# A change to a kernel

A Trainium2 kernel in Tile for eight cores. Each change is traced through the code before it is run; then its result is given, and at the end why.

## The inputs

From the reference program:

~~~python
D_MODEL = 2048
BATCH = 1
SEQ = 256
DEPTH = 2
N_EVEN = (DEPTH + 1) // 2
N_ODD = DEPTH // 2
D_FF = 256 * ((8 * D_MODEL + 3 * 256 - 1) // (3 * 256))
A_WIDTH = D_MODEL
A_CHUNK = 128
A_GROUP = 128
A_HEADS = A_WIDTH // A_GROUP
B_HEAD_DIM = 64
B_WIDTH = D_MODEL
B_HEADS = B_WIDTH // B_HEAD_DIM
B_GROUPS = 4
B_HPG = B_HEADS // B_GROUPS
B_STATE = 128
B_CONV = 4
B_CHUNK = 128
B_CONV_CH = B_WIDTH + 2 * B_GROUPS * B_STATE
AB_IN = 2 * A_WIDTH + B_WIDTH + B_CONV_CH + B_HEADS
AB_MIX = A_WIDTH + B_WIDTH
ATT_HEAD_DIM = 128
N_ATT_HEADS = D_MODEL // ATT_HEAD_DIM
D_HEADS = N_ATT_HEADS // 4
C_HEADS = N_ATT_HEADS - D_HEADS
C_WIDTH = C_HEADS * ATT_HEAD_DIM
D_WIDTH = D_HEADS * ATT_HEAD_DIM
CD_IN = 3 * (C_WIDTH + D_WIDTH)
CD_MIX = C_WIDTH + D_WIDTH
C_QBLOCK = 128
MOBA_BLOCK = 256
MOBA_TOPK = 3
MOBA_QSUB = 32
kernel_name = "hybrid_gmlp_ssd_stickbreak_moba_block"
~~~

The reference program's inputs, by name, type and shape, before any split over the cores:

~~~text
x: bfloat16 [1, 256, 2048]
c: bfloat16 [1, 2048]
norm_mix_g: bfloat16 [2, 2048]
norm_ffn_g: bfloat16 [2, 2048]
ada_w: bfloat16 [2, 2048, 12288]
ada_b: bfloat16 [2, 12288]
ffn_w_gate: bfloat16 [2, 2048, 5632]
ffn_w_up: bfloat16 [2, 2048, 5632]
ffn_w_down: bfloat16 [2, 5632, 2048]
ab_w_in: bfloat16 [1, 2048, 9248]
ab_w_out: bfloat16 [1, 4096, 2048]
gm_ln_g: bfloat16 [1, 2048]
gm_ln_b: bfloat16 [1, 2048]
gm_w_s: bfloat16 [1, 16, 128, 128]
gm_b_s: bfloat16 [1, 16, 128]
ssd_conv_w: bfloat16 [1, 4, 3072]
ssd_conv_b: bfloat16 [1, 3072]
ssd_dt_bias: bfloat16 [1, 32]
ssd_a_log: bfloat16 [1, 32]
ssd_d: bfloat16 [1, 32]
ssd_norm_g: bfloat16 [1, 2048]
cd_w_in: bfloat16 [1, 2048, 6144]
cd_w_out: bfloat16 [1, 2048, 2048]
moba_q_norm_g: bfloat16 [1, 128]
moba_k_norm_g: bfloat16 [1, 128]
~~~

## The kernel

This version passes the check below. Parts that the changes do not touch are left out, as marked.

~~~python
import numpy as np
import concourse.bass as bass
from concourse import mybir
BF = mybir.dt.bfloat16
F32 = mybir.dt.float32
ALU = mybir.AluOpType
AF = mybir.ActivationFunctionType
AX = mybir.AxisListType
G8 = [list(range(8))]
AXES = ("core_a", "core_b", "hbm")
D = 2048
EPS = 1e-6
NEG_BIG = -1e30
NAD = 6
SCALE = 128 ** -0.5
def input_shard_spec():
    return {
        "ffn_w_gate": (None, None, AXES),
        "ffn_w_up": (None, None, AXES),
        "ffn_w_down": (None, AXES, None),
        "cd_w_out": (None, AXES, None),
        "gm_w_s": (None, AXES, None, None),
        "gm_b_s": (None, AXES, None),
        "ssd_dt_bias": (None, AXES),
        "ssd_a_log": (None, AXES),
        "ssd_d": (None, AXES),
        "x": (None, None, AXES),
        "norm_mix_g": (None, AXES),
        "norm_ffn_g": (None, AXES),
        "gm_ln_g": (None, AXES),
        "gm_ln_b": (None, AXES),
        "ssd_norm_g": (None, AXES),
    }
def kernel(tc, ins, outs):
    nc = tc.nc
    sp, act, dve, pe, pool_e = nc.sync, nc.scalar, nc.vector, nc.tensor, nc.gpsimd
    from contextlib import ExitStack
    es = ExitStack()
    with es:
        cst = es.enter_context(tc.sbuf_pool(name="cst", bufs=1))
        wp = es.enter_context(tc.sbuf_pool(name="wp", bufs=1))
        wk = es.enter_context(tc.sbuf_pool(name="wk", bufs=2))
        pmm = es.enter_context(tc.psum_pool(name="pmm", bufs=5))
        psm = es.enter_context(tc.psum_pool(name="psm", bufs=3))
        def C(name, shape, dt=F32):
            return cst.tile(shape, dt, name=name)
        ALIAS = {"nsq": "sq", "xb": "vn", "fin": "vn2", "lm": "xc", "e_t": "cvt", "spt": "sg", "w_t": "vT", "wtt": "vsq",
                 "qksq": "guT", "vraw": "szT", "qk": "yy", "yat": "ya", "yT": "sgt", "yzg": "sgt", "yz": "act",
                 "yb": "act", "sge": "yy", "xdt": "a2as", "vtk": "a2as", "ysq": "cvt", "yo": "cvt"}
        ONE = {"xc", "cvt", "vT", "vsq", "guT", "szT", "xtok", "cbm", "xdt", "xw", "Ssb", "yo", "ytok", "yT", "yz", "ysq", "yzg",
               "yb", "vtk", "vn2", "ya2", "zt", "vn"}
        def W(name, shape, dt=F32):
            tag = ALIAS.get(name, name)
            return wk.tile(shape, dt, name=name, tag=tag, bufs=1 if tag in ONE else 2)
        def MM(name):
            return pmm.tile([128, 512], F32, name=name, tag="mm")
        def SM(name, shape=(128, 512), dt=F32):
            return psm.tile(list(shape), dt, name=name, tag="sm")
        pid = sp.partition_id()
        sp256 = sp.snap(pid * 256)
        sp128g = sp.snap((pid // 2) * 128)
# ... lines 62 to 68 left out
        def wdma(out, in_, cost=0.8):
            i = sp.dma_start(out=out, in_=in_)
            tot = 0.0
            for j in range(len(last) - 1, -1, -1):
                tot += last[j][1]
                if tot >= 2.9:
                    tc.add_manual_dep(i.ins, last[j][0].ins.name,
                                      mybir.DependencyInfo(mybir.DependencyClass.Sync, mybir.DependencyReason.DATA),
                                      reason="pace")
                    break
            last.append((i, cost))
            for _ in range(1):
                if small:
                    small.pop(0)()
            return i
        def wa(name):
            return wp.tile([128, 2048], BF, name=name, tag="wa", bufs=14)
        def wd(name):
            return wp.tile([128, 2048], BF, name=name, tag="wd", bufs=NAD)
        def kview(w2d):
            return w2d.rearrange("(k p) n -> p k n", p=128)
        cT = C("cT", [16, 128], BF)
        act.dma_start(out=cT[:], in_=ins["c"].rearrange("o (k p) -> (o k) p", p=128))
        xt = C("xt", [128, 2, 256], BF)
        act.dma_start(out=xt[:], in_=ins["x"][0].rearrange("(h p) n -> p h n", p=128))
        V1 = C("V1", [16, 256], BF)
        act.dma_start(out=V1[12:14, :], in_=ins["norm_mix_g"][:, :])
        act.dma_start(out=V1[14:16, :], in_=ins["norm_ffn_g"][:, :])
        sp.dma_start(out=V1[0:12, :], in_=ins["ada_b"].rearrange("l (c d) -> (l c) d", c=6)[:, bass.ds(sp256, 256)])
        def later(out, in_):
            small.append(lambda: sp.dma_start(out=out, in_=in_))
        V2 = C("V2", [12, 256], BF)
        dve.memset(V2[:], 0.0)
        later(V2[0:1, :], ins["ssd_norm_g"][:, :])
        later(V2[1:5, :], ins["ssd_conv_w"][0][:, bass.ds(sp256, 256)])
        later(V2[11:12, 0:128], ins["moba_q_norm_g"][:, :])
        cbr = C("cbr", [1, 512], BF)
        later(cbr[:, 0:256], ins["ssd_conv_b"][:, bass.ds(sp256, 256)])
        for j in range(2):
            cs = slice(128 * j, 128 * j + 128)
            later(V2[6:10, cs], ins["ssd_conv_w"][0][:, bass.ds(sp128g + 2048 + 512 * j, 128)])
            later(cbr[:, 256 + 128 * j:384 + 128 * j], ins["ssd_conv_b"][:, bass.ds(sp128g + 2048 + 512 * j, 128)])
        later(V2[11:12, 128:256], ins["moba_k_norm_g"][:, :])
        h4 = C("h4", [128, 12], BF)
        later(h4[:, 0:4], ins["ssd_dt_bias"][:, :].broadcast_to([128, 4]))
        later(h4[:, 4:8], ins["ssd_a_log"][:, :].broadcast_to([128, 4]))
        later(h4[:, 8:12], ins["ssd_d"][:, :].broadcast_to([128, 4]))
        gws = C("gws", [128, 2, 128], BF)
        later(gws[:], ins["gm_w_s"][0].rearrange("h t s -> t h s"))
        lngb = C("lngb", [128, 2, 256], BF)
        later(lngb[:, 0, :], ins["gm_ln_g"][:, :].broadcast_to([128, 256]))
        later(lngb[:, 1, :], ins["gm_ln_b"][:, :].broadcast_to([128, 256]))
        bs = C("bs", [1, 256], BF)
        later(bs[:], ins["gm_b_s"][:, :, :].rearrange("o h t -> o (h t)"))
        tab = np.zeros((8, 8), np.float32)
        for r in range(8):
            s_ = 1.0 if r >= 6 else 0.0
            tab[r] = [s_, 1 - s_, -s_, -(1 - s_), s_ / 128, s_ * EPS + 1 - s_, 0, 0]
        seltab = nc.inline_tensor(tab, name="seltab")
        SEL = C("SEL", [128, 8])
        later(SEL[:], seltab[bass.ds(pid, 1), :].broadcast_to([128, 8]))
        ones_f = C("ones_f", [128, 128])
        dve.memset(ones_f[:], 1.0)
        id_f = C("id_f", [128, 128])
        pool_e.affine_select(out=id_f[:], in_=ones_f[:], pattern=[[-1, 128]], compare_op=ALU.is_equal,
                             fill=0.0, base=0, channel_multiplier=1)
        tri_f = C("tri_f", [128, 128])
        pool_e.affine_select(out=tri_f[:], in_=ones_f[:], pattern=[[1, 128]], compare_op=ALU.is_ge,
                             fill=0.0, base=0, channel_multiplier=-1)
        tri2 = C("tri2", [128, 128])
        pool_e.affine_select(out=tri2[:], in_=ones_f[:], pattern=[[-1, 128]], compare_op=ALU.is_ge,
                             fill=0.0, base=0, channel_multiplier=1)
        id_b = C("id_b", [128, 128], BF)
        tri_b = C("tri_b", [128, 128], BF)
        dve.tensor_copy(out=tri_b[:], in_=tri_f[:])
        dve.tensor_copy(out=id_b[:], in_=id_f[:])
        onec = C("onec", [128, 2], BF)
        dve.memset(onec[:], 1.0)
# ... lines 147 to 150 left out
        L = {}
        def kview(w2d):
            return w2d.rearrange("(k p) n -> p k n", p=128)
        def load256(src, off, name, alloc):
            t = []
            for q in range(2):
                w = alloc(name)
                v = w[:].rearrange("p (k n) -> p k n", k=8)
                for e in range(2):
                    wdma(v[:, 4 * e:4 * e + 4, :], src[:, 8 * q + 4 * e:8 * q + 4 * e + 4, bass.ds(off, 256)])
                t.append(w)
            return t
        def ada_load(l, c):
            L["ada", l, c] = load256(kview(ins["ada_w"][l]), sp256 + c * 2048, "ada", wd)
        def gu_load(l):
            t = []
            gv = kview(ins["ffn_w_gate"][l])
            uv = kview(ins["ffn_w_up"][l])
            for q in range(8):
                w = wp.tile([128, 2, 1408], BF, name="wg", tag="wg", bufs=8)
                wdma(w[:, :, 0:704], gv[:, 2 * q:2 * q + 2, :], 1.1)
                wdma(w[:, :, 704:1408], uv[:, 2 * q:2 * q + 2, :], 1.1)
                t.append(w)
            L["gu", l] = t
        def down_load(l):
            t = []
            for i in range(6):
                w = wa("wdn")
                if i == 0:
                    wdma(w[64:128, :], ins["ffn_w_down"][l][0:64, :])
                else:
                    wdma(w[:], ins["ffn_w_down"][l][128 * i - 64:128 * i + 64, :], 1.6)
                t.append(w)
            L["down", l] = t
# ... lines 185 to 202 left out
        for kt in range(4):
            w = wa("abo")
            off = (2048 if kt >= 2 else 0) + 128 * (kt % 2)
            wdma(w[:], ins["ab_w_out"][0][bass.ds(sp256 + off, 128), :], 1.6)
            L["about"].append(w)
        while small:
            small.pop(0)()
# ... lines 210 to 221 left out
        for i in range(2):
            w = wa("cdo")
            wdma(w[:], ins["cd_w_out"][0][128 * i:128 * i + 128, :], 1.6)
            L["cdout"].append(w)
        for c in (2, 4, 3):
            ada_load(1, c)
# ... lines 228 to 231 left out
        for h in range(2):
            ugf.append(C(f"ug{h}", [128, 8, 130]))
            ug.append(ugf[h][:].bitcast(BF))
            rd.append(C(f"rd{h}", [128, 8, 256], BF))
        lnx = [C("lnx", [128, 8, 4])]
        ybx = [C("ybx", [128, 8, 2])]
        cc = es.enter_context(tc.collective(replica_groups=G8, sems=22,
                                            shared_outs=[t_[:] for t_ in ugf + rd + lnx + ybx]))
        es.enter_context(tc.manual_schedule(engines={mybir.EngineType.PE, mybir.EngineType.Pool, mybir.EngineType.DVE,
                                                   mybir.EngineType.Activation}))
        sem_i = [0]
        def send(dst, src, **kw):
            s_ = cc.sems[sem_i[0]]
            sem_i[0] += 1
            inc = cc.remote_dma_broadcast_einops(dst, src, remote_sem=s_, **kw)
            cc.wait_inc(s_, inc, acquire=[dst])
        def weave(dense, *sides):
            sides = list(sides)
            for _ in dense:
                for g in list(sides):
                    if next(g, "end") == "end":
                        sides.remove(g)
        def drain(*gens):
            gens = list(gens)
            while gens:
                for g in list(gens):
                    if next(g, "end") == "end":
                        gens.remove(g)
        def seq(*gens):
            for g in gens:
                yield from g
        pc = SM("pc", [128, 512], BF)
        pe.transpose(pc[:, 0:16], cT[:], id_b[0:16, 0:16])
        cact = C("cact", [128, 16], BF)
        cth = C("cth", [128, 16])
        chf = C("chf", [128, 16])
        act.preload_act_table_set("gelu_apprx_tanh_and_others")
        act.activation(out=cth[:], in_=pc[:, 0:16], func=AF.Tanh, scale=0.5)
        dve.tensor_scalar(out=chf[:], in0=pc[:, 0:16], scalar1=0.5, scalar2=None, op0=ALU.mult)
        dve.scalar_tensor_tensor(out=cact[:], in0=cth[:], scalar=1.0, in1=chf[:], op0=ALU.add, op1=ALU.mult)
        vec1 = C("vec1", [128, 2, 16])
        pv = SM("pv", [128, 512], BF)
        for j in range(2):
            pe.transpose(pv[:, 16 * j:16 * j + 16], V1[:, 128 * j:128 * j + 128], id_b[0:16, 0:16])
        dve.tensor_copy(out=vec1[:], in_=pv[:, 0:32].rearrange("p (j n) -> p j n", j=2))
        xo = C("xo", [128, 2, 256])
        for h in range(2):
            px = SM("px", [128, 512], BF)
            for j in range(2):
                pe.transpose(px[:, 128 * j:128 * j + 128], xt[:, h, 128 * j:128 * j + 128], id_b[:])
            dve.tensor_copy(out=xo[:, :, 128 * h:128 * h + 128],
                            in_=px[:, 0:256].rearrange("p (j t) -> p j t", j=2))
        mods = C("mods", [128, 2, 6, 2])
        gsc = C("gsc", [128, 2, 2, 2])
        gate1 = C("gate1", [128, 2, 2, 2])
        def ada_mm(l, c):
            t = L["ada", l, c]
            ps = SM("pada")
            for j in range(2):
                for k in range(16):
                    pe.matmul(ps[:, j:j + 1], t[k // 8][:, (k % 8) * 256 + 128 * j:(k % 8) * 256 + 128 * j + 128],
                              cact[:, k:k + 1], start=(k == 0), stop=(k == 15))
                yield
            dve.tensor_tensor(out=mods[:, l, c, :].unsqueeze(2), in0=ps[:, 0:2].unsqueeze(2),
                              in1=vec1[:, :, 6 * l + c:6 * l + c + 1], op=ALU.add)
            w = 1 if c >= 3 else 0
            if c % 3 == 1:
                row = 12 + 2 * w + l
                dve.scalar_tensor_tensor(out=gsc[:, l, w, :].unsqueeze(2), in0=mods[:, l, c, :].unsqueeze(2), scalar=1.0,
                                         in1=vec1[:, :, row:row + 1], op0=ALU.add, op1=ALU.mult)
            elif c % 3 == 2:
                dve.tensor_scalar(out=gate1[:, l, w, :], in0=mods[:, l, c, :], scalar1=1.0, scalar2=None, op0=ALU.add)
        def norm_send(l, w, h):
            ts = slice(128 * h, 128 * h + 128)
            payf = W("pay", [128, 130])
            pay = payf[:].bitcast(BF)
            sq = W("nsq", [128, 2, 128], BF)
            dve.tensor_scalar(out=pay[:, 0:128], in0=xo[:, 0, ts], scalar1=gsc[:, l, w, 0:1], scalar2=None, op0=ALU.mult)
            act.activation(out=sq[:], in_=xo[:, :, ts], func=AF.Square)
            act.mul(out=pay[:, 129:257], in_=xo[:, 1, ts], mul=gsc[:, l, w, 1:2])
            for j in range(2):
                dve.tensor_copy(out=pay[:, 129 * j + 128:129 * j + 129], in_=mods[:, l, 3 * w, j:j + 1])
            yield
            ps = SM("pns")
            for j in range(2):
                pe.matmul(ps[:, 0:1], sq[:, j, :], onec[:, 0:1], start=(j == 0), stop=(j == 1))
            dve.tensor_copy(out=payf[:, 129:130], in_=ps[:, 0:1])
            send(ugf[h][:], payf[:], repeat="R p f -> S p R f")
        drain(ada_mm(0, 1))
        drain(ada_mm(0, 0))
        for h in range(2):
            drain(norm_send(0, 0, h))
        vec2 = C("vec2", [128, 2, 12])
        cdiag = C("cdiag", [128, 4, 4, 128], BF)
# ... lines 326 to 331 left out
        def mixer_consts():
            pv2 = SM("pv2", [128, 512], BF)
            for j in range(2):
                pe.transpose(pv2[:, 16 * j:16 * j + 12], V2[:, 128 * j:128 * j + 128], id_b[0:12, 0:12])
            dve.tensor_copy(out=vec2[:], in_=pv2[:, 0:32].rearrange("p (j n) -> p j n", j=2)[:, :, 0:12])
            for t in range(4):
                for k in range(4):
                    col = vec2[:, t, 1 + k:2 + k] if t < 2 else vec2[:, t - 2, 6 + k:7 + k]
                    dve.tensor_scalar(out=cdiag[:, t, k, :], in0=id_b[:], scalar1=col, scalar2=0.5, op0=ALU.mult,
                                      op1=ALU.mult)
        def mixer_consts2():
            for hd in range(4):
                dve.tensor_scalar(out=dskip[:, hd, :], in0=id_b[:], scalar1=h4f[:, 8 + hd:9 + hd], scalar2=None,
                                  op0=ALU.mult)
            pw = SM("pw", [128, 512], BF)
            for j in range(2):
                pe.transpose(pw[:, 128 * j:128 * j + 128], gws[:, j, :], id_b[:])
            for j in range(2):
                dve.tensor_tensor(out=wT[:, j, :], in0=pw[:, 128 * j:128 * j + 128], in1=tri_f[:], op=ALU.mult)
            yield
        NEGF = C("NEGF", [128, 256])
        gqk = C("gqk", [128, 1])
        def attn_consts():
            dve.memset(NEGF[:, 0:128], 0.0)
            dve.scalar_tensor_tensor(out=NEGF[:, 128:256], in0=id_f[:], scalar=SEL[:, 1:2], in1=tri2[:],
                                     op0=ALU.mult, op1=ALU.subtract)
            dve.tensor_scalar(out=NEGF[:, 128:256], in0=NEGF[:, 128:256], scalar1=1.0, scalar2=NEG_BIG,
                              op0=ALU.add, op1=ALU.mult)
            dve.tensor_tensor(out=gqk[:], in0=vec2[:, 0, 11:12], in1=vec2[:, 1, 11:12], op=ALU.mult)
            dve.tensor_scalar(out=gqk[:], in0=gqk[:], scalar1=SEL[:, 0:1], scalar2=SEL[:, 1:2], op0=ALU.mult, op1=ALU.add)
        def rsq_col(src_ap, n, scale, eps, name):
            t = W(name + "t", [128, n])
            dve.tensor_scalar(out=t[:], in0=src_ap, scalar1=scale, scalar2=eps, op0=ALU.mult, op1=ALU.add)
            r = W(name + "r", [128, n])
            pool_e.tensor_tensor(out=r[:], in0=t[:], in1=mhalf[:, 0:n], op=ALU.pow)
            return r
        def bc_diag(col):
            dg = W("dg", [128, 128])
            dve.tensor_scalar(out=dg[:], in0=id_f[:], scalar1=col, scalar2=None, op0=ALU.mult)
            return dg
        def bc_mm(dg):
            ps = SM("pbc")
            pe.matmul(ps[:, 0:128], ones_f[:], dg[:], start=True, stop=True)
            return ps
        def rs_begin(h):
            ss = W("nss", [128, 1])
            dve.tensor_reduce(out=ss[:], in_=ugf[h][:, :, 129:130].rearrange("p r o -> p (r o)"), axis=AX.X, op=ALU.add)
            r = rsq_col(ss[:], 1, 1.0 / D, EPS, "nr")
            return r, bc_diag(r[:])
        def rs_end(dg):
            ps = bc_mm(dg)
            bc = W("nbc", [128, 128])
            act.copy(out=bc[:], in_=ps[:, 0:128])
            return bc
        def mv(h, k, n=129):
            return ug[h][:, k // 2, 129 * (k % 2):129 * (k % 2) + n]
        def scaled(ps, n, bc):
            pv_ = ps[:, 0:129 * n].rearrange("p (n f) -> p n f", n=n)
            t = W("ev", [128, 3, 128])
            dve.tensor_tensor(out=t[:, 0:n, :], in0=pv_[:, :, 0:128], in1=bc[:].unsqueeze(1).broadcast_to([128, n, 128]),
                              op=ALU.mult)
            sh = W("evs", [128, 3])
            act.copy(out=sh[:, 0:n].unsqueeze(2), in_=pv_[:, :, 128:129])
            return t, sh
        def fin2(ps, bc, out, func=AF.Identity):
            t, sh = scaled(ps, 2, bc)
            for j in range(2):
                act.activation(out=out[:, j, :], in_=t[:, j, :], func=func, bias=sh[:, j:j + 1])
        def proj2(h, wt, name, out):
            ps = MM(name)
            for j in range(2):
                for k in range(16):
                    c0 = (k % 8) * 256 + 128 * j
                    pe.matmul(ps[:, 129 * j:129 * j + 129], wt[k // 8][:, c0:c0 + 128], mv(h, k),
                              start=(k == 0), stop=(k == 15))
                yield
            out.append(ps)
        def out_proj(h, kts, split):
            src = W("a2as", [128, 16, 128], BF)
            banks = [MM("po") for _ in range(4)]
            def mm(g, m, i):
                wt, mvv = kts[i]
                p0 = 64 if mvv.shape[0] == 64 else 0
                c0 = (4 * g + m) * 128
                pe.matmul(banks[g][:, 128 * m:128 * m + 128], wt[p0:128, c0:c0 + 128], mvv,
                          start=(i == 0 and (m == 0 or split == 0)), stop=(i == len(kts) - 1 and (m == 3 or split == 0)))
# ... lines 418 to 435 left out
        def resid(l, w, h):
            ps = SM("pred")
            for r in range(8):
                pe.matmul(ps[:, 0:256], id_b[:], rd[h][:, r, :], start=(r == 0), stop=(r == 7))
            ts = slice(128 * h, 128 * h + 128)
            for j in range(2):
                dve.scalar_tensor_tensor(out=xo[:, j, ts], in0=ps[:, 128 * j:128 * j + 128],
                                         scalar=gate1[:, l, w, j:j + 1], in1=xo[:, j, ts], op0=ALU.mult, op1=ALU.add)
            yield
        def chain(l, w, h, delay):
            for _ in range(delay):
                yield
            yield from resid(l, w, h)
            yield from norm_send(l + w, 1 - w, h)
        S = dict(r=[None] * 2, bc=[None] * 2)
        xraw = C("xraw", [128, 4, 259], BF)
        dve.memset(xraw[:, :, 0:3], 0.0)
        def need(d, *keys):
            while not all(k in d for k in keys):
                yield
        def ab_xs(h):
            S["r"][h], dg = rs_begin(h)
            o = []
            yield from proj2(h, L["xs"], "pxs", o)
            S["bc"][h] = rs_end(dg)
            fin2(o[0], S["bc"][h], xraw[:, 0:2, 3 + 128 * h:131 + 128 * h])
        def ab_bc(h):
            o = []
            yield from proj2(h, L["bc"], "pbc", o)
            fin2(o[0], S["bc"][h], xraw[:, 2:4, 3 + 128 * h:131 + 128 * h])
# ... lines 466 to 482 left out
        def hold(key, name):
            def f(h):
                S[key, h] = []
                yield from proj2(h, L[key], name, S[key, h])
            return f
        ab_v, ab_u = hold("v", "pv1"), hold("u", "pu")
        vT = W("vT", [128, 2, 2, 128], BF)
        vsq = W("vsq", [128, 2, 2, 128], BF)
        gu = W("guT", [128, 2, 2, 128], BF)
        sz = W("szT", [128, 2, 2, 128], BF)
        def ab_v_act():
            for h in range(2):
                fin2(S["v", h][0], S["bc"][h], vT[:, h], AF.Gelu_apprx_tanh)
            act.activation(out=vsq[:], in_=vT[:], func=AF.Square)
            S["vsq"] = True
            return
            yield
        def ab_u_act():
            for h in range(2):
                fin2(S["u", h][0], S["bc"][h], gu[:, h], AF.Gelu_apprx_tanh)
            S["gu"] = True
            return
            yield
        def ab_z(h):
            o = []
            yield from proj2(h, L["z"], "pz", o)
            zt = W("zt", [128, 2, 128])
            t, sh = scaled(o[0], 2, S["bc"][h])
            dve.tensor_tensor(out=t[:, 0:2, :], in0=t[:, 0:2, :], in1=sh[:, 0:2].unsqueeze(2).broadcast_to([128, 2, 128]),
                              op=ALU.add)
            act.activation(out=zt[:], in_=t[:, 0:2, :], func=AF.Tanh, scale=0.5)
            dve.scalar_tensor_tensor(out=sz[:, h], in0=zt[:], scalar=1.0, in1=t[:, 0:2, :], op0=ALU.add, op1=ALU.mult)
            S["sz", h] = True
        def ssd():
# ... lines 517 to 570 left out
            M = [None, None]
# ... lines 572 to 661 left out
        def gmlp():
# ... lines 663 to 711 left out
            S["ya"] = ya
        def ab_out(h):
            kts = [(L["about"][j], S["ya"][:, h, j, :]) for j in range(2)]
            kts += [(L["about"][2 + j], S["yb"][:, h, j, :]) for j in range(2)]
            yield from out_proj(h, kts, 2)
        acts = [None, None]
        GROUPS = ((0, 1, 2), (5, 6, 7), (3, 4), (8, 9, 10))
        def up_evac(h, tiles, ps, bc, sg, a):
            n = len(tiles)
            t, sh = scaled(ps, n, bc)
            for i, c in enumerate(tiles):
                if c <= 5:
                    act.activation(out=sg[64:128, c, :], in_=t[0:64, i, :], func=AF.Silu, bias=sh[0:64, i:i + 1])
                if c <= 4:
                    act.activation(out=sg[0:64, c + 1, :], in_=t[64:128, i, :], func=AF.Silu, bias=sh[64:128, i:i + 1])
                if c >= 5:
                    p0 = 64 if c == 5 else 0
                    dve.scalar_tensor_tensor(out=a[p0:128, c - 5, :], in0=t[p0:128, i, :], scalar=sh[p0:128, i:i + 1],
                                             in1=sg[p0:128, c - 5, :], op0=ALU.add, op1=ALU.mult)
        def ffn_up(l, h, kouter):
            r, dg = rs_begin(h)
            bc = None
            sg = W("sgt", [128, 6, 128], BF)
            a = W("act", [128, 6, 128], BF)
            acts[h] = a
            def mm(ps, i, c, k, start, stop):
                pe.matmul(ps[:, 129 * i:129 * i + 129], L["gu", l][k // 2][:, k % 2, 128 * c:128 * c + 128], mv(h, k),
                          start=start, stop=stop)
            if kouter:
                banks = [MM("pgu") for _ in range(4)]
                for k in range(16):
                    for ps, tiles in zip(banks, GROUPS):
                        for i, c in enumerate(tiles):
                            mm(ps, i, c, k, k == 0 and i == 0, k == 15 and i == len(tiles) - 1)
                    if k == 3:
                        bc = rs_end(dg)
                    if k % 2 == 1:
                        yield
                for ps, tiles in zip(banks, GROUPS):
                    up_evac(h, tiles, ps, bc, sg, a)
            else:
                for tiles in GROUPS:
                    ps = MM("pgu")
                    for i, c in enumerate(tiles):
                        for k in range(16):
                            mm(ps, i, c, k, k == 0, k == 15)
                        if i < len(tiles) - 1:
                            yield
                    if bc is None:
                        bc = rs_end(dg)
                    up_evac(h, tiles, ps, bc, sg, a)
                    yield
        def ffn_down(l, h):
            kts = [(L["down", l][i], acts[h][64 if i == 0 else 0:128, i, :]) for i in range(6)]
            yield from out_proj(h, kts, 3)
        kall = C("kall", [128, 2, 256], BF)
        vtok = [C(f"vtok{h}", [128, 2, 128], BF) for h in range(2)]
        A = [dict(), dict()]
        def cd_proj(h):
            s = A[h]
            ts = slice(128 * h, 128 * h + 128)
            r, dg = rs_begin(h)
            o = []
            yield from proj2(h, L["k"], "pk", o)
            bc = rs_end(dg)
            qk = W("qk", [128, 4, 128], BF)
            fin2(o[0], bc, qk[:, 2:4, :])
            yield from proj2(h, L["q"], "pq", o)
            fin2(o[1], bc, qk[:, 0:2, :])
            sq = W("qksq", [128, 4, 128], BF)
            act.activation(out=sq[:], in_=qk[:], func=AF.Square)
            s["sq"], s["qk"] = sq, qk
            yield from proj2(h, L["vv"], "pvv", o)
            vr = W("vraw", [128, 2, 128], BF)
            fin2(o[2], bc, vr)
            s["vr"] = vr
        def attn(h):
            s = A[h]
            ts = slice(128 * h, 128 * h + 128)
            yield from need(s, "sq")
            yield
            ps = SM("pqs")
            for i in range(4):
                pe.matmul(ps[:, i:i + 1], s["sq"][:, i, :], onec[:, 0:1], start=True, stop=True)
            r4 = rsq_col(ps[:, 0:4], 4, SEL[:, 4:5], SEL[:, 5:6], "qr")
            qsc = W("qsc", [128, 2])
            dve.tensor_scalar(out=qsc[:], in0=r4[:, 0:2], scalar1=SCALE, scalar2=None, op0=ALU.mult)
            dgs = [bc_diag(r4[:, 2 + i:3 + i]) for i in range(2)]
            yield
            for i in range(2):
                pb = bc_mm(dgs[i])
                dve.scalar_tensor_tensor(out=kall[:, i, ts], in0=s["qk"][:, 2 + i, :], scalar=gqk[:], in1=pb[:, 0:128],
                                         op0=ALU.mult, op1=ALU.mult)
            yield from need(s, "vr")
            pt = SM("pvt2", [128, 512], BF)
            for i in range(2):
                pe.transpose(pt[:, 128 * i:128 * i + 128], s["vr"][:, i, :], id_b[:])
            act.copy(out=vtok[h][:].rearrange("p i t -> p (i t)"), in_=pt[:, 0:256])
            K = 128 * (h + 1)
            neg = NEGF[:, 128:256] if h == 0 else NEGF[:]
            pl = SM("plog")
            plv = pl[:, 0:2 * K].rearrange("p (i k) -> p i k", i=2)
            for i in range(2):
                pe.matmul(plv[:, i, :], s["qk"][:, i, :], kall[:, i, 0:K], start=True, stop=True)
            lm_t = W("lm", [128, 2, 256])
            lm = lm_t[:, :, 0:K]
            for i in range(2):
                dve.scalar_tensor_tensor(out=lm[:, i, :], in0=plv[:, i, :], scalar=qsc[:, i:i + 1], in1=neg,
                                         op0=ALU.mult, op1=ALU.add)
            mx = W("mx", [128, 2])
            dve.tensor_reduce(out=mx[:], in_=lm, axis=AX.X, op=ALU.max)
            e_t = W("e_t", [128, 2, 256])
            e = e_t[:, :, 0:K]
            act.activation(out=e, in_=lm, func=AF.Abs)
            act.activation(out=e, in_=e, func=AF.Exp, scale=-1.0)
            act.activation(out=e, in_=e, func=AF.Ln, bias=1.0)
            spt = W("spt", [128, 2, 256])
            spv = spt[:, :, 0:K]
            dve.scalar_tensor_tensor(out=spv, in0=lm, scalar=0.0, in1=e, op0=ALU.max, op1=ALU.add)
            P = e
            one_b = ones_f[:, 0:1].broadcast_to([128, K])
            for i in range(2):
                dve.tensor_tensor_scan(out=P[:, i, :], data0=one_b, data1=spv[:, i, :], initial=0.0,
                                       op0=ALU.mult, op1=ALU.add)
            bias = W("abias", [128, 2])
            dve.tensor_scalar(out=bias[:], in0=mx[:], scalar1=SEL[:, 2:3], scalar2=None, op0=ALU.mult)
            dve.scalar_tensor_tensor(out=bias[:].unsqueeze(2), in0=P[:, :, K - 1:K], scalar=SEL[:, 3:4],
                                     in1=bias[:].unsqueeze(2), op0=ALU.mult, op1=ALU.add)
            dve.tensor_tensor(out=spv, in0=P, in1=spv, op=ALU.subtract)
            dve.scalar_tensor_tensor(out=lm, in0=spv, scalar=SEL[:, 1:2], in1=lm, op0=ALU.mult, op1=ALU.add)
            w_t = W("w_t", [128, 2, 256], BF)
            wv = w_t[:, :, 0:K]
            sm = W("smx", [128, 2])
            for i in range(2):
                act.activation(out=wv[:, i, :], in_=lm[:, i, :], func=AF.Exp, bias=bias[:, i:i + 1],
                               accum_out=sm[:, i:i + 1])
            dve.tensor_scalar(out=sm[:], in0=sm[:], scalar1=SEL[:, 0:1], scalar2=SEL[:, 1:2], op0=ALU.mult, op1=ALU.add)
            dve.reciprocal(out=sm[:], in_=sm[:])
            for i in range(2):
                dve.tensor_scalar(out=wv[:, i, :], in0=wv[:, i, :], scalar1=sm[:, i:i + 1], scalar2=None, op0=ALU.mult)
            for _ in range(6):
                yield
            pt = SM("pwt", [128, 512], BF)
            nb = h + 1
            for i in range(2):
                for b in range(nb):
                    o = (i * nb + b) * 128
                    pe.transpose(pt[:, o:o + 128], wv[:, i, 128 * b:128 * b + 128], id_b[:])
            wtt = W("wtt", [128, 512], BF)
            dve.tensor_copy(out=wtt[:, 0:256 * nb], in_=pt[:, 0:256 * nb])
            yield
            po = SM("pyo2")
            for i in range(2):
                for b in range(nb):
                    o = (i * nb + b) * 128
                    pe.matmul(po[:, 128 * i:128 * i + 128], vtok[b][:, i, :], wtt[:, o:o + 128],
                              start=(b == 0), stop=(b == nb - 1))
            y = W("yat", [128, 2, 128], BF)
            act.copy(out=y[:].rearrange("p i t -> p (i t)"), in_=po[:, 0:256])
            s["y"] = y
        def cd_out(h):
            yield from out_proj(h, [(L["cdout"][i], A[h]["y"][:, i, :]) for i in range(2)], 0)
        def final(h, delay):
            for _ in range(delay):
                yield
            yield from resid(1, 1, h)
            xb = W("xb", [128, 2, 128], BF)
            dve.tensor_copy(out=xb[:], in_=xo[:, :, 128 * h:128 * h + 128])
            yield
            pf = SM("pfin", [128, 512], BF)
            for j in range(2):
                pe.transpose(pf[:, 128 * j:128 * j + 128], xb[:, j, :], id_b[:])
            fin = W("fin", [128, 128])
            act.copy(out=fin[:].bitcast(BF), in_=pf[:, 0:256])
            send(ugf[h][:, :, 0:128], fin[:], repeat="R p f -> S p R f")
            sp.dma_start(out=outs[0][0][128 * h:128 * h + 128, :].rearrange("p (r f) -> p r f", r=8),
                         in_=ug[h][:, :, 0:256])
        def take(gen, n):
            for _ in range(n):
                if next(gen, "end") == "end":
                    return
                yield
        mixer_consts()
        sd, gm = ssd(), gmlp()
        weave(seq(ab_xs(0), ab_xs(1), ab_bc(0), ab_bc(1), ab_dt(), mixer_consts2()))
        weave(seq(ab_v(0), ab_v(1)), sd)
        while "exp" not in S:
            next(sd)
        act.preload_act_table_set("gelu_apprx_tanh_and_others")
        weave(seq(ab_v_act(), ab_u(0), ab_u(1), ab_u_act(), ab_z(0), ab_z(1)), sd, gm)
        drain(gm)
        while "yb" not in S:
            next(sd, None)
        weave(ada_mm(0, 2))
        weave(ab_out(0))
        weave(ab_out(1), seq(ada_mm(0, 4), ada_mm(0, 3)))
        drain(chain(0, 0, 0, 0))
        act.preload_act_table_set("silu_and_others")
        weave(ffn_up(0, 0, True), chain(0, 0, 1, 1))
        u1 = ffn_up(0, 1, False)
        weave(take(u1, 6))
        drain(ffn_down(0, 0))
        c0, c1 = chain(0, 1, 0, 3), chain(0, 1, 1, 0)
        f = seq(ada_mm(0, 5), ada_mm(1, 1), ada_mm(1, 0))
        weave(u1, f)
        weave(ffn_down(0, 1), f, c0)
        drain(f, c0)
        attn_consts()
        act.preload_act_table_set("natural_log_exp_and_others")
        a0, a1 = attn(0), attn(1)
        weave(cd_proj(0), a0)
        drain(c1)
        weave(cd_proj(1), a0, a1)
        drain(a0)
        weave(cd_out(0), a1)
        f = seq(ada_mm(1, 2), ada_mm(1, 4), ada_mm(1, 3))
        c0 = chain(1, 0, 0, 6)
        weave(f, a1)
        drain(a1)
        drain(cd_out(1))
        drain(c0)
        act.preload_act_table_set("silu_and_others")
        weave(ffn_up(1, 0, True), chain(1, 0, 1, 1))
        u1 = ffn_up(1, 1, False)
        weave(take(u1, 6))
        drain(ffn_down(1, 0))
        f0 = final(0, 4)
        weave(u1, ada_mm(1, 5))
        weave(ffn_down(1, 1), f0)
        drain(f0)
        drain(final(1, 0))
~~~

## The check

Each version is built for the chip and then run in the instruction-level simulator with its race detector on. The run must end, and the outputs must be finite and agree with the reference within bounds. A version can fail by a data race, a semaphore race, a deadlock, NaN or inf, wrong values, a read of memory that it has not written, or a refusal by the build. The simulator fills memory that was never written with NaN and refuses most reads of bytes that still belong to an earlier tile. Tile gives a tile its slot at its first write; tiles of one tag take their slots in the order in which the code first writes them, while other ready work may be reordered; a deadlock over slots is found when the kernel is built.

## Change 1, to the kernel above

~~~diff
--- before.py
+++ after.py
@@ -44,9 +44,10 @@
         psm = es.enter_context(tc.psum_pool(name="psm", bufs=3))
         def C(name, shape, dt=F32):
             return cst.tile(shape, dt, name=name)
-        ALIAS = {"nsq": "sq", "xb": "vn", "fin": "vn2", "lm": "xc", "e_t": "cvt", "spt": "sg", "w_t": "vT", "wtt": "vsq",
+        ALIAS = {"nsq": "sq", "xb": "vn", "fin": "vn2", "negt": "dg", "w_t": "vT", "wtt": "vsq",
                  "qksq": "guT", "vraw": "szT", "qk": "yy", "yat": "ya", "yT": "sgt", "yzg": "sgt", "yz": "act",
-                 "yb": "act", "sge": "yy", "xdt": "a2as", "vtk": "a2as", "ysq": "cvt", "yo": "cvt"}
+                 "yb": "act", "sge": "yy", "xdt": "a2as", "vtk": "a2as", "ysq": "cvt", "yo": "cvt",
+                 "xt": "act", "gws": "act", "V1": "sgt", "V2": "sgt", "cT": "sq", "keep": "xc", "e_t": "cvt", "R": "sg"}
         ONE = {"xc", "cvt", "vT", "vsq", "guT", "szT", "xtok", "cbm", "xdt", "xw", "Ssb", "yo", "ytok", "yT", "yz", "ysq", "yzg",
                "yb", "vtk", "vn2", "ya2", "zt", "vn"}
         def W(name, shape, dt=F32):
@@ -87,17 +88,17 @@
             return wp.tile([128, 2048], BF, name=name, tag="wd", bufs=NAD)
         def kview(w2d):
             return w2d.rearrange("(k p) n -> p k n", p=128)
-        cT = C("cT", [16, 128], BF)
+        cT = W("cT", [16, 128], BF)
         act.dma_start(out=cT[:], in_=ins["c"].rearrange("o (k p) -> (o k) p", p=128))
-        xt = C("xt", [128, 2, 256], BF)
+        xt = W("xt", [128, 2, 256], BF)
         act.dma_start(out=xt[:], in_=ins["x"][0].rearrange("(h p) n -> p h n", p=128))
-        V1 = C("V1", [16, 256], BF)
+        V1 = W("V1", [16, 256], BF)
         act.dma_start(out=V1[12:14, :], in_=ins["norm_mix_g"][:, :])
         act.dma_start(out=V1[14:16, :], in_=ins["norm_ffn_g"][:, :])
         sp.dma_start(out=V1[0:12, :], in_=ins["ada_b"].rearrange("l (c d) -> (l c) d", c=6)[:, bass.ds(sp256, 256)])
         def later(out, in_):
             small.append(lambda: sp.dma_start(out=out, in_=in_))
-        V2 = C("V2", [12, 256], BF)
+        V2 = W("V2", [12, 256], BF)
         dve.memset(V2[:], 0.0)
         later(V2[0:1, :], ins["ssd_norm_g"][:, :])
         later(V2[1:5, :], ins["ssd_conv_w"][0][:, bass.ds(sp256, 256)])
@@ -113,7 +114,7 @@
         later(h4[:, 0:4], ins["ssd_dt_bias"][:, :].broadcast_to([128, 4]))
         later(h4[:, 4:8], ins["ssd_a_log"][:, :].broadcast_to([128, 4]))
         later(h4[:, 8:12], ins["ssd_d"][:, :].broadcast_to([128, 4]))
-        gws = C("gws", [128, 2, 128], BF)
+        gws = W("gws", [128, 2, 128], BF)
         later(gws[:], ins["gm_w_s"][0].rearrange("h t s -> t h s"))
         lngb = C("lngb", [128, 2, 256], BF)
         later(lngb[:, 0, :], ins["gm_ln_g"][:, :].broadcast_to([128, 256]))
@@ -123,7 +124,7 @@
         tab = np.zeros((8, 8), np.float32)
         for r in range(8):
             s_ = 1.0 if r >= 6 else 0.0
-            tab[r] = [s_, 1 - s_, -s_, -(1 - s_), s_ / 128, s_ * EPS + 1 - s_, 0, 0]
+            tab[r] = [s_, 1 - s_, -(1 - s_) / 2, (1 - s_) / 2 + s_, s_ / 128, s_ * EPS + 1 - s_, 0, 0]
         seltab = nc.inline_tensor(tab, name="seltab")
         SEL = C("SEL", [128, 8])
         later(SEL[:], seltab[bass.ds(pid, 1), :].broadcast_to([128, 8]))
@@ -245,6 +246,11 @@
             sem_i[0] += 1
             inc = cc.remote_dma_broadcast_einops(dst, src, remote_sem=s_, **kw)
             cc.wait_inc(s_, inc, acquire=[dst])
+        def take(gen, n):
+            for _ in range(n):
+                if next(gen, "end") == "end":
+                    return
+                yield
         def weave(dense, *sides):
             sides = list(sides)
             for _ in dense:
@@ -349,16 +355,17 @@
             for j in range(2):
                 dve.tensor_tensor(out=wT[:, j, :], in0=pw[:, 128 * j:128 * j + 128], in1=tri_f[:], op=ALU.mult)
             yield
-        NEGF = C("NEGF", [128, 256])
+        NEGB = C("NEGB", [128, 128], BF)
         gqk = C("gqk", [128, 1])
+        zcol = C("zcol", [128, 1])
         def attn_consts():
-            dve.memset(NEGF[:, 0:128], 0.0)
-            dve.scalar_tensor_tensor(out=NEGF[:, 128:256], in0=id_f[:], scalar=SEL[:, 1:2], in1=tri2[:],
+            t = W("negt", [128, 128])
+            dve.scalar_tensor_tensor(out=t[:], in0=id_f[:], scalar=SEL[:, 1:2], in1=tri2[:],
                                      op0=ALU.mult, op1=ALU.subtract)
-            dve.tensor_scalar(out=NEGF[:, 128:256], in0=NEGF[:, 128:256], scalar1=1.0, scalar2=NEG_BIG,
-                              op0=ALU.add, op1=ALU.mult)
+            dve.tensor_scalar(out=NEGB[:], in0=t[:], scalar1=1.0, scalar2=NEG_BIG, op0=ALU.add, op1=ALU.mult)
             dve.tensor_tensor(out=gqk[:], in0=vec2[:, 0, 11:12], in1=vec2[:, 1, 11:12], op=ALU.mult)
             dve.tensor_scalar(out=gqk[:], in0=gqk[:], scalar1=SEL[:, 0:1], scalar2=SEL[:, 1:2], op0=ALU.mult, op1=ALU.add)
+            dve.memset(zcol[:], 0.0)
         def rsq_col(src_ap, n, scale, eps, name):
             t = W(name + "t", [128, n])
             dve.tensor_scalar(out=t[:], in0=src_ap, scalar1=scale, scalar2=eps, op0=ALU.mult, op1=ALU.add)
@@ -794,8 +801,9 @@
             for i in range(4):
                 pe.matmul(ps[:, i:i + 1], s["sq"][:, i, :], onec[:, 0:1], start=True, stop=True)
             r4 = rsq_col(ps[:, 0:4], 4, SEL[:, 4:5], SEL[:, 5:6], "qr")
-            qsc = W("qsc", [128, 2])
+            qsc, qsh = W("qsc", [128, 2]), W("qsh", [128, 2])
             dve.tensor_scalar(out=qsc[:], in0=r4[:, 0:2], scalar1=SCALE, scalar2=None, op0=ALU.mult)
+            dve.tensor_scalar(out=qsh[:], in0=r4[:, 0:2], scalar1=0.5 * SCALE, scalar2=None, op0=ALU.mult)
             dgs = [bc_diag(r4[:, 2 + i:3 + i]) for i in range(2)]
             yield
             for i in range(2):
@@ -808,48 +816,41 @@
                 pe.transpose(pt[:, 128 * i:128 * i + 128], s["vr"][:, i, :], id_b[:])
             act.copy(out=vtok[h][:].rearrange("p i t -> p (i t)"), in_=pt[:, 0:256])
             K = 128 * (h + 1)
-            neg = NEGF[:, 128:256] if h == 0 else NEGF[:]
-            pl = SM("plog")
-            plv = pl[:, 0:2 * K].rearrange("p (i k) -> p i k", i=2)
+            pls = []
             for i in range(2):
-                pe.matmul(plv[:, i, :], s["qk"][:, i, :], kall[:, i, 0:K], start=True, stop=True)
-            lm_t = W("lm", [128, 2, 256])
-            lm = lm_t[:, :, 0:K]
+                pl = SM("plog")
+                pls.append(pl)
+                pe.matmul(pl[:, 0:K], s["qk"][:, i, :], kall[:, i, 0:K], start=True, stop=False)
+                pe.matmul(pl[:, K - 128:K], id_b[:], NEGB[:], start=False, stop=True)
+            th = W("keep", [128, 2, 256])
+            mx = W("mx", [128, 2])
+            e_t = W("e_t", [128, 2, 256])
+            sm = W("smx", [128, 2])
             for i in range(2):
-                dve.scalar_tensor_tensor(out=lm[:, i, :], in0=plv[:, i, :], scalar=qsc[:, i:i + 1], in1=neg,
-                                         op0=ALU.mult, op1=ALU.add)
-            mx = W("mx", [128, 2])
-            dve.tensor_reduce(out=mx[:], in_=lm, axis=AX.X, op=ALU.max)
-            e_t = W("e_t", [128, 2, 256])
-            e = e_t[:, :, 0:K]
-            act.activation(out=e, in_=lm, func=AF.Abs)
-            act.activation(out=e, in_=e, func=AF.Exp, scale=-1.0)
-            act.activation(out=e, in_=e, func=AF.Ln, bias=1.0)
-            spt = W("spt", [128, 2, 256])
-            spv = spt[:, :, 0:K]
-            dve.scalar_tensor_tensor(out=spv, in0=lm, scalar=0.0, in1=e, op0=ALU.max, op1=ALU.add)
-            P = e
-            one_b = ones_f[:, 0:1].broadcast_to([128, K])
+                act.activation(out=th[:, i, 0:K], in_=pls[i][:, 0:K], func=AF.Tanh, scale=qsh[:, i:i + 1])
+                dve.tensor_reduce(out=mx[:, 1 - i:2 - i], in_=pls[1 - i][:, 0:K], axis=AX.X, op=ALU.max)
+            nmx = W("nmx", [128, 2])
+            dve.scalar_tensor_tensor(out=nmx[:], in0=mx[:], scalar=-1.0, in1=qsc[:], op0=ALU.mult, op1=ALU.mult)
             for i in range(2):
-                dve.tensor_tensor_scan(out=P[:, i, :], data0=one_b, data1=spv[:, i, :], initial=0.0,
+                act.activation(out=e_t[:, i, 0:K], in_=pls[i][:, 0:K], func=AF.Exp, scale=qsc[:, i:i + 1],
+                               bias=nmx[:, i:i + 1], accum_out=sm[:, i:i + 1])
+            R = W("R", [128, 2, 260])
+            dve.memset(R[:, :, K:K + 1], 1.0)
+            dve.tensor_scalar(out=th[:, :, 0:K], in0=th[:, :, 0:K], scalar1=SEL[:, 2:3], scalar2=SEL[:, 3:4],
+                              op0=ALU.mult, op1=ALU.add)
+            zb = zcol[:].broadcast_to([128, K])
+            for i in range(2):
+                dve.tensor_tensor_scan(out=R[:, i, 0:K][:, ::-1], data0=th[:, i, 0:K][:, ::-1], data1=zb, initial=1.0,
                                        op0=ALU.mult, op1=ALU.add)
-            bias = W("abias", [128, 2])
-            dve.tensor_scalar(out=bias[:], in0=mx[:], scalar1=SEL[:, 2:3], scalar2=None, op0=ALU.mult)
-            dve.scalar_tensor_tensor(out=bias[:].unsqueeze(2), in0=P[:, :, K - 1:K], scalar=SEL[:, 3:4],
-                                     in1=bias[:].unsqueeze(2), op0=ALU.mult, op1=ALU.add)
-            dve.tensor_tensor(out=spv, in0=P, in1=spv, op=ALU.subtract)
-            dve.scalar_tensor_tensor(out=lm, in0=spv, scalar=SEL[:, 1:2], in1=lm, op0=ALU.mult, op1=ALU.add)
+            dve.reciprocal(out=sm[:], in_=sm[:])
+            dve.tensor_scalar(out=sm[:], in0=sm[:], scalar1=SEL[:, 0:1], scalar2=None, op0=ALU.mult)
+            dve.tensor_tensor(out=th[:, :, 0:K], in0=R[:, :, 1:K + 1], in1=R[:, :, 0:K], op=ALU.subtract)
             w_t = W("w_t", [128, 2, 256], BF)
             wv = w_t[:, :, 0:K]
-            sm = W("smx", [128, 2])
             for i in range(2):
-                act.activation(out=wv[:, i, :], in_=lm[:, i, :], func=AF.Exp, bias=bias[:, i:i + 1],
-                               accum_out=sm[:, i:i + 1])
-            dve.tensor_scalar(out=sm[:], in0=sm[:], scalar1=SEL[:, 0:1], scalar2=SEL[:, 1:2], op0=ALU.mult, op1=ALU.add)
-            dve.reciprocal(out=sm[:], in_=sm[:])
-            for i in range(2):
-                dve.tensor_scalar(out=wv[:, i, :], in0=wv[:, i, :], scalar1=sm[:, i:i + 1], scalar2=None, op0=ALU.mult)
-            for _ in range(6):
+                dve.scalar_tensor_tensor(out=wv[:, i, :], in0=e_t[:, i, 0:K], scalar=sm[:, i:i + 1], in1=th[:, i, 0:K],
+                                         op0=ALU.mult, op1=ALU.add)
+            for _ in range(5):
                 yield
             pt = SM("pwt", [128, 512], BF)
             nb = h + 1
@@ -898,45 +899,46 @@
         while "exp" not in S:
             next(sd)
         act.preload_act_table_set("gelu_apprx_tanh_and_others")
-        weave(seq(ab_v_act(), ab_u(0), ab_u(1), ab_u_act(), ab_z(0), ab_z(1)), sd, gm)
+        weave(seq(ab_v_act(), ab_u(0), ab_u(1), ab_u_act()), sd)
+        weave(seq(ab_z(0), ab_z(1), ada_mm(0, 2), ada_mm(0, 4), ada_mm(0, 3)), sd, gm)
         drain(gm)
+        o0 = ab_out(0)
+        weave(take(o0, 4), sd)
         while "yb" not in S:
             next(sd, None)
-        weave(ada_mm(0, 2))
-        weave(ab_out(0))
-        weave(ab_out(1), seq(ada_mm(0, 4), ada_mm(0, 3)))
-        drain(chain(0, 0, 0, 0))
-        act.preload_act_table_set("silu_and_others")
-        weave(ffn_up(0, 0, True), chain(0, 0, 1, 1))
-        u1 = ffn_up(0, 1, False)
-        weave(take(u1, 6))
-        drain(ffn_down(0, 0))
-        c0, c1 = chain(0, 1, 0, 3), chain(0, 1, 1, 0)
+        drain(o0)
+        c0, c1 = chain(0, 0, 0, 3), chain(0, 0, 1, 1)
+        weave(ab_out(1), c0)
+        drain(c0)
+        def ffn_stage(l, n1, n0, f):
+            act.preload_act_table_set("silu_and_others")
+            weave(ffn_up(l, 0, False), n1)
+            drain(n1)
+            weave(ffn_down(l, 0))
+            weave(ffn_up(l, 1, False), f, n0)
+            weave(ffn_down(l, 1), f, n0)
         f = seq(ada_mm(0, 5), ada_mm(1, 1), ada_mm(1, 0))
-        weave(u1, f)
-        weave(ffn_down(0, 1), f, c0)
+        c0 = chain(0, 1, 0, 5)
+        ffn_stage(0, c1, c0, f)
         drain(f, c0)
         attn_consts()
-        act.preload_act_table_set("natural_log_exp_and_others")
+        act.preload_act_table_set("exp_and_others")
         a0, a1 = attn(0), attn(1)
-        weave(cd_proj(0), a0)
+        c1 = chain(0, 1, 1, 1)
+        weave(cd_proj(0), c1)
         drain(c1)
-        weave(cd_proj(1), a0, a1)
+        f = seq(ada_mm(1, 2), ada_mm(1, 4), ada_mm(1, 3))
+        weave(take(a0, 4))
+        weave(cd_proj(1), a0)
         drain(a0)
         weave(cd_out(0), a1)
-        f = seq(ada_mm(1, 2), ada_mm(1, 4), ada_mm(1, 3))
         c0 = chain(1, 0, 0, 6)
-        weave(f, a1)
+        weave(f, a1, c0)
         drain(a1)
-        drain(cd_out(1))
+        c1 = chain(1, 0, 1, 1)
+        weave(cd_out(1), c0)
         drain(c0)
-        act.preload_act_table_set("silu_and_others")
-        weave(ffn_up(1, 0, True), chain(1, 0, 1, 1))
-        u1 = ffn_up(1, 1, False)
-        weave(take(u1, 6))
-        drain(ffn_down(1, 0))
-        f0 = final(0, 4)
-        weave(u1, ada_mm(1, 5))
-        weave(ffn_down(1, 1), f0)
+        f0 = final(0, 5)
+        ffn_stage(1, c1, f0, ada_mm(1, 5))
         drain(f0)
         drain(final(1, 0))
~~~

### Trace

1. The hunks, in order.
 - `ALIAS`: drops `lm` and `spt`. Adds `negt`→`dg`, `keep`→`xc`, `R`→`sg`, `xt`/`gws`→`act`, `V1`/`V2`→`sgt`, `cT`→`sq`.
 - `cT`, `xt`, `V1`, `V2`, `gws` move from pool `cst` to `wk`.
 - `tab`: columns 2 and 3 of `SEL` change.
 - `take` is also defined earlier.
 - `NEGF` (fp32, 256 columns) becomes `NEGB` (bf16, 128 columns). `zcol` is new.
 - `attn`: `qsh` is new, two `plog` tiles, mask added by matmul, tanh and reversed product scan, new softmax merge, 5 yields instead of 6.
 - Driver: `ada_mm` moves, `take(o0, 4)`, `ffn_stage`, new chain placement, `exp_and_others`.

2. Moved constants. Tag `act` has two slots: `xt` takes one and `gws` the other. `xt` is last read by the `px` transposes, and `gws` by the `pw` transposes in `mixer_consts2`. The `yz`/`yb` writers in `ssd` are started only after that weave, so both releases, by reads on PE, come before them in the code. `V1` and `V2` hold both `sgt` slots until `pv` and `pv2`, also before `ssd` starts. `cT` holds one of two `sq` slots, and `pc` reads it before `norm_send`. `V1` rows 0:12, 12:14 and 14:16 are written, and `V2` is memset whole. No slot cycle appears in the printed lines. Pool `cst` shrinks by over 3 KiB; `R` adds 32 bytes per `sg` slot at most.

3. Mask. `tri2` is 1 for f ≤ p. On a softmax core (s=1) `t = -tri2`, so `(t+1)*NEG_BIG` masks f > p. On a stick-breaking core (s=0) the diagonal is masked too. `pe.matmul(pl[:, K - 128:K], id_b[:], NEGB[:], start=False, stop=True)` gives id.T @ NEGB = NEGB, queries on partitions, added on the columns that the first matmul marked. For K=256, columns 0:128 get no `stop`. The Trainium skill's PSUM page says `last_mm` has no observable effect, so the sum is complete. Both operands are bf16 and -1e30 fits bf16's range. Each `pl` has its own bank, so the second `start=True` clears nothing of the first.

4. Stick algebra. For s=0, `SEL[2] = -0.5` and `SEL[3] = 0.5`: `th` becomes 0.5 - 0.5·tanh(z/2) = 1 - sigmoid(z). A masked key has tanh = -1, hence 1 exactly. The scan, state = data0·state + 0, runs from key K-1 down, so R[j] is the product over k ≥ j. `R[:, :, K:K+1]` is memset to 1. R[j+1] - R[j] = sigmoid(z_j)·Π_{k>j}(1 - sigmoid), the stick weight. For s=1, `th` is 1 everywhere, R is 1 and the difference is 0. R columns 0:K+1 are all written before the subtraction. The reversed operands have step -1 along the free dimension, with partitions still in dim 0.

5. Softmax term. `mx` column 1 is written on trip i=0 and column 0 on i=1, both before `nmx`. `sm` is filled by `accum_out`, inverted, then multiplied by `SEL[0]`. For s=1 this is e/sum + 0. For s=0 it is e·0 + th, right only if e and 1/sum are finite.

6. Is 1/sum finite on every row? The suspect is h=0, row 0, s=0: all 128 keys are masked. bf16(1e30) has significand 202/128, and small logits vanish beside it, so every pl equals mx. `qsc` is 128^-0.5, since r4 = pow(1, -0.5) = 1. `nmx` is the fp32 rounding of the product. If the activation rounds in·scale to fp32 before adding the bias, the two cancel exactly: exp(0)=1, sum 128, finite.

7. The other reading: the skill's ScalarE page states scale and bias as one fused multiply-add with a single rounding. By hand, 101·11863283 = 1198191583, which drops 7 bits with remainder 95, so `nmx` is rounded up. A fused result is then positive and enormous: exp gives inf, 1/inf = 0, and inf·0 = NaN in `wv`. This is a genuine hazard on silicon. The check runs in the simulator, and whether its activation is fused is not shown by any line. The suspicion stays open, as the one numerical risk. Rows 1..127 and all of h=1 have an unmasked key, and s=1 keeps its diagonal, so only this row is exposed.

8. ACT tables. The block now uses Tanh, Exp, Square, Identity and Copy. The skill lists tanh and exp together in `exp_and_others`; Ln and Abs are gone with the old code.

9. Attention slots. `keep` (`xc`) and `e_t` (`cvt`) have one buffer each. `drain(a0)` precedes the first step of `a1`, so `a0`'s last read of `th` is issued before `a1`'s tanh. `take(a0, 4)` carries `a0` past `sq`, both `dgs` and `vr`, so `cd_proj(1)` can rewrite `guT`, `szT` and `dg` without a cycle. `plog` needs two of three `psm` slots; the earlier `a1` tiles in that step are each consumed before more are needed.

10. FFN chain order. `ffn_up(l, 1, False)` yields 3+3+2+3 = 11 times. `f` advances before `n0`. On tick 3 `ada_mm(0,5)` ends and writes `gate1`; on tick 5 `ada_mm(1,1)` ends; on tick 7 `ada_mm(1,0)` ends. `n0` has delay 5, so `resid` comes on tick 6 and `norm_send(1,0,0)` first reads `gsc` and `mods` on tick 7, after `f`. For layer 1, `c0` with delay 6 spends its delay on the 6 yields of `f`, and its `resid` follows all three adas.

11. Remote overwrites. `norm_send(1,0,0)` overwrites `ugf[0]` on every core. Its `resid` waits for `rd[0]` from all cores, each from an `ffn_down(0,0)` fed by all reads of `ug[0]`. In the other direction, `ffn_down(0,1)` into `rd[1]` follows `norm_send(0,1,1)`, which follows `resid(0,0,1)` on each core. The printed calls of `send` and the out-projections keep their number, so the 22 semaphores suffice as before.

12. `weave(take(o0, 4), sd)` comes before the loop `while "yb" not in S`. The first step of `ab_out(0)` evaluates `S["yb"][:, h, j, :]` eagerly, so the key must already exist. `ssd` now has 4 + 10 woven steps after the `exp` loop (formerly 8 before the loop). Where `ssd` sets the key is left out, so whether 14 steps reach it cannot be read here. Ada tiles are consumed in the same order as before; `ada_mm(0,4)` and `ada_mm(0,3)` now precede `ab_out`, and the load lines that would settle the slot order are left out.

13. Weighing. No printed line gives a race, deadlock or unwritten read. The algebra matches on both kinds of core. The riskiest new access is the exp of the fully masked row: with separately rounded product and sum, `nmx` built from the same `mx` and `qsc` closes it; with a fused add, E would come first. The `S["yb"]` lookup ranks next, unseen. The forecast is a pass, with moderate doubt.

Verdict before the run: it passes the check (chance of passing: 62 in 100).

### Result

The version produced NaN or inf.

~~~text
concourse.bass_interp.WorkerFailure: Worker process crashed during simulation: 1 (exit code 1), 2 (exit code 1), 3 (exit code 1), 4 (exit code 1), 5 (exit code 1), 6 (exit code 1)
Worker 1 raised bass_rust.NonfiniteError: dt.float32@plog_2541_set:[[512, 128], [1, 128]]_acted has 128 nonfinite elements, 0.78125%
(The other workers' errors are in this exception's `raised`, and on stderr.)
~~~

## Trying a fix

Step 7 found it. The 128 nonfinite elements of the activated `plog_2541`, 0.78125% of 128 by 128, fit the exp of one fully masked row; six workers crash, as many as stick-breaking cores. A repair must bound that row's rounding remainder, which a smaller mask does at its source.

~~~diff
--- before.py
+++ after.py
@@ -363,5 +363,5 @@
             dve.scalar_tensor_tensor(out=t[:], in0=id_f[:], scalar=SEL[:, 1:2], in1=tri2[:],
                                      op0=ALU.mult, op1=ALU.subtract)
-            dve.tensor_scalar(out=NEGB[:], in0=t[:], scalar1=1.0, scalar2=NEG_BIG, op0=ALU.add, op1=ALU.mult)
+            dve.tensor_scalar(out=NEGB[:], in0=t[:], scalar1=1.0, scalar2=-1e6, op0=ALU.add, op1=ALU.mult)
             dve.tensor_tensor(out=gqk[:], in0=vec2[:, 0, 11:12], in1=vec2[:, 1, 11:12], op=ALU.mult)
             dve.tensor_scalar(out=gqk[:], in0=gqk[:], scalar1=SEL[:, 0:1], scalar2=SEL[:, 1:2], op0=ALU.mult, op1=ALU.add)
~~~

The masked product is now about -88000, whose fp32 rounding error is below 0.01, so exp stays finite and the largest term is near 1. Other masked keys still underflow in exp and saturate tanh at -1. On softmax cores the mask shrinks with q's rms, yet 1e6 leaves ample room for ordinary inputs. No space or instruction changes. The first crash may hide wrong values or a race in the later chains. Chance of passing: 83 in 100.

The patched version passed the check.

The pass confirms that the row's exp is now finite and that no other fault showed; the patched version was not run on a chip. The patch cures the fault and keeps the change whole. It gives up mask margin, which now depends on the logits and q's rms staying ordinary. "A repair must bound that row's rounding remainder" is too strong: taking the maximum out of the bias by the selector and guarding the sum, as before the change, would also serve while the logits stay ordinary.

## Why change 1 failed

The Trainium skill's ScalarE page gives `scale * in + bias` as one multiply-add with a single rounding. A bias that was already rounded to fp32 therefore leaves the product's rounding remainder, about 2.4e21 at a product near 9e28.

Before the change, `SEL[:, 2:3]` was 0 on stick-breaking cores and took the masked maximum out of `bias`, and `SEL[:, 1:2]` was added before `reciprocal`.

A chip would likely be harmed too (not run), unless its exp saturates to a finite value at so large an input.

The trace in hindsight. Step 7 reached the cause with the right row, cores and arithmetic. Step 6 is a true conditional. The error lies in the end of step 7 and in step 13, which gave a chance to the separately rounded reading against the page that step 7 cites. Step 7 cited the fused multiply-add and then set it aside because "whether its activation is fused is not shown by any line", and step 13 forecast a pass on that. Nothing was left to chance on a schedule: `NEGB` and `SEL` are constants, so row 0 overflows for any logits too small to move -1e30.

The removal of the old guards on the bias and the sum was printed in the diff, and step 5 noted the need for a finite sum without marking the loss. The patched version does not bring those guards back. It makes the mask small enough that the remainder is harmless, and the sum of row 0 then stays finite and nonzero.

To carry over. When a change shifts a softmax by its row maximum through an activation's scale and bias, check rows in which every key is masked: with a fused scale-and-bias, a bias rounded at about 1e29 can leave a remainder far beyond what exp can take. Check also that any sum later zeroed by a selector stays finite and nonzero before the reciprocal.
